# A change to a kernel

A Trainium2 kernel in Tile for eight cores. Each change is traced through the code before it is run; then its result is given, and at the end why.

## The inputs

From the reference program:

~~~python
D_MODEL = 1024
BATCH = 1
SEQ = 2048
DEPTH = 1
N_MEM = 256
HEAD_DIM = 64
SB_HEADS = 6
DSA_HEADS = 6
MEM_HEADS = 4
SB_W = SB_HEADS * HEAD_DIM
DSA_W = DSA_HEADS * HEAD_DIM
MEM_W = MEM_HEADS * HEAD_DIM
MIX_W = SB_W + DSA_W + MEM_W
KV_RANK = 128
IDX_HEADS = 8
IDX_DIM = 32
TOPK_MAX = 256
N_BUCKETS = 32
MAX_DISTANCE = 128
BLOCK_Q = 128
RMS_EPS = 1e-6
IN_SPLITS = (SB_W, SB_W, SB_W, SB_W,
             DSA_W, KV_RANK, DSA_W, IDX_HEADS * IDX_DIM, IDX_DIM, IDX_HEADS,
             MEM_W, MEM_W)
IN_COLS = sum(IN_SPLITS)
kernel_name = "hymba_sb_dsa_mem_hybrid"
_drawn_inputs = setup_float32
def setup_float32(seed: int = 0) -> dict:
    key = jax.random.key(0)
    ks = jax.random.split(key, 12)
    f32 = jnp.float32
    x = jax.random.normal(ks[0], (BATCH, SEQ, D_MODEL), f32)
    mem = jax.random.normal(ks[1], (BATCH, N_MEM, D_MODEL), f32)
    pre_norm_g = 1.0 + 0.05 * jax.random.normal(ks[2], (DEPTH, D_MODEL), f32)
    post_norm_g = 1.0 + 0.05 * jax.random.normal(ks[3], (DEPTH, D_MODEL), f32)
    w_in = jax.random.normal(ks[4], (DEPTH, D_MODEL, IN_COLS), f32) * D_MODEL ** -0.5
    w_uk = jax.random.normal(ks[5], (DEPTH, KV_RANK, DSA_HEADS, HEAD_DIM), f32) * KV_RANK ** -0.5
    w_uv = jax.random.normal(ks[6], (DEPTH, KV_RANK, DSA_HEADS, HEAD_DIM), f32) * KV_RANK ** -0.5
    kv_norm_g = 1.0 + 0.05 * jax.random.normal(ks[7], (DEPTH, KV_RANK), f32)
    w_mem_kv = jax.random.normal(ks[8], (DEPTH, D_MODEL, 2 * MEM_W), f32) * D_MODEL ** -0.5
    w_out = jax.random.normal(ks[9], (DEPTH, MIX_W, D_MODEL), f32) * MIX_W ** -0.5
    rel_bias = 0.5 * jax.random.normal(ks[10], (N_BUCKETS, DSA_HEADS), f32)
    return {"x": x, "mem": mem, "pre_norm_g": pre_norm_g, "post_norm_g": post_norm_g,
            "w_in": w_in, "w_uk": w_uk, "w_uv": w_uv, "kv_norm_g": kv_norm_g,
            "w_mem_kv": w_mem_kv, "w_out": w_out, "rel_bias": rel_bias}
def setup_float32(seed=0):
    import zlib
    import numpy as np
    out = dict(_drawn_inputs(seed))
    spreads = {}
    factors = {'kv_norm_g': 4.053}
    for name, (base, spread) in spreads.items():
        noise = np.random.default_rng([zlib.crc32(name.encode()), seed]).standard_normal(out[name].shape)
        drawn = base * np.exp(spread * noise) if base else spread * noise
        out[name] = __import__('jax').numpy.asarray(drawn.astype(out[name].dtype))
    for name, factor in factors.items():
        out[name] = (out[name] * factor).astype(out[name].dtype)
    return out
def setup_inputs():
    return {k: jnp.asarray(v).astype(jnp.bfloat16) for k, v in setup_float32(0).items()}
~~~

## The kernel

This version passes the check below. Parts that the changes do not touch are left out, as marked.

~~~python
import contextlib
import math
import numpy as np
import ml_dtypes
import concourse.bass as bass
import concourse.tile as tile
from concourse import mybir
from concourse.alu_op_type import AluOpType as A
AF = mybir.ActivationFunctionType
F32 = mybir.dt.float32
BF = mybir.dt.bfloat16
FH = mybir.dt.float16
FR = mybir.dt.float32r
PSUM = bass.MemoryType.PSUM
DRAM = bass.MemoryType.DRAM
ET = mybir.EngineType
D = 1024
S = 2048
NQ = 256
HD = 64
EPS = 1e-6
TOPK = 256
N_COARSE = 7
N_FINE = 10
C_SBQ, C_SBK, C_SBV, C_SBG = 0, 384, 768, 1152
C_DQ, C_CKV, C_DG, C_IQ, C_IK, C_IW, C_MQ, C_MG = 1536, 1920, 2048, 2432, 2688, 2720, 2728, 2984
NCOL = 3240
def input_shard_spec():
    return {"w_mem_kv": (None, None, ("core_a", "core_b", "hbm"))}
def _bucket(n):
    n = np.maximum(n, 0)
    nf = np.maximum(n, 1).astype(np.float32)
    large = 16 + (np.log(nf / np.float32(16)) / np.float32(math.log(8.0)) * np.float32(16)).astype(np.int32)
    return np.where(n < 16, n, np.minimum(large, 31))
def _consts():
    bf = ml_dtypes.bfloat16
    p = np.arange(128)
    ident = np.eye(128, dtype=np.float32)
    tri = -(p[:, None] >= p[None, :]).astype(np.float32)
    sel = np.zeros((128, 16), np.float32)
    sel[p, p % 16] = 1.0
    hl = ((p % 32) >= 16).astype(np.float32)[:, None]
# ... lines 43 to 65 left out
def kernel(tc, ins, outs):
# ... lines 67 to 76 left out
    for j in range(16):
        noff.append(noff[-1] + nn[j])
    NT = noff[16]
    pid = nc.sync.partition_id()
    evs = [0]
    def evac(out_, in_, scale=None):
        evs[0] += 1
        if evs[0] % 2:
            if scale is None:
                return nc.vector.tensor_copy(out_, in_)
            else:
                return nc.vector.tensor_scalar(out_, in_, scale, None, A.mult)
        else:
            return nc.scalar.activation(out_, in_, AF.Copy, scale=1.0 if scale is None else scale)
    def held(on, f, *args, **kw):
        one = f(*args, **kw)
        for o in on if isinstance(on, list) else [on]:
            tc.add_manual_dep(one.ins, o.ins.name, mybir.DependencyInfo(
                mybir.DependencyClass.Sync, mybir.DependencyReason.DATA), reason="held")
        return one
    stack = contextlib.ExitStack()
    with stack:
        per = stack.enter_context(tc.tile_pool(name="per", bufs=1))
        tmp = stack.enter_context(tc.tile_pool(name="tmp", bufs=2))
        rl = stack.enter_context(tc.tile_pool(name="rl", bufs=6))
        ov = stack.enter_context(tc.tile_pool(name="ov", bufs=1))
        ps = stack.enter_context(tc.tile_pool(name="ps", bufs=1, space=PSUM))
        def bank(shape, dt, nm, b):
            return ps.tile(shape, dt, name=nm, offset=2048 * b)
        MSG = 768 + 256 + 256 + 256 + 128
        com = per.tile([128, 336], BF, name="com")
        core = per.tile([128, 1056], BF, name="core")
        Qa = per.tile([128, 6, 256], BF, name="Qa")
        msgall = per.tile([128, 8, MSG], BF, name="msgall")
        qlat = per.tile([128, 6, 256], BF, name="qlat")
        mqT = per.tile([128, 2, 256], BF, name="mqT")
        gate = per.tile([128, 8, 256], BF, name="gate")
        mix = per.tile([128, 8, 256], BF, name="mix")
        iq4 = per.tile([128, 4, 8, 16], FR, name="iq4")
        identh = per.tile([128, 128], FH, name="identh")
        Wall = per.tile([128, 16, 32], FH, name="Wall")
        Dt = per.tile([128, 6, 32], BF, name="Dt")
        ones = per.tile([128, 64], BF, name="ones")
        zer = per.tile([128, 512], BF, name="zer")
        wuv = per.tile([128, 6, 64], BF, name="wuv")
        rstd = per.tile([128, 4], F32, name="rstd")
        mhalf = per.tile([128, 1], F32, name="mhalf")
        kvg = per.tile([128, 2], F32, name="kvg")
        hl = per.tile([128, 1], F32, name="hl")
        preg = per.tile([128, 8], BF, name="preg")
        pregf = per.tile([128, 8], F32, name="pregf")
        kvgb = per.tile([128, 1], BF, name="kvgb")
        rb = per.tile([32, 6], BF, name="rb")
        rb31 = per.tile([32, 6], BF, name="rb31")
        rbd = per.tile([32, 6], BF, name="rbd")
        ss = per.tile([128, 4], F32, name="ss")
        css = per.tile([128, 2], F32, name="css")
        am = per.tile([128, 8], F32, name="am")
        ident, tri, selc = com[:, 0:128], com[:, 128:256], com[:, 256:272]
        Mq, sbm, sb01 = core[:, 0:1024], core[:, 1024:1040], core[:, 1040:1056]
        ejb = com[:, 288:336]
        o_ = [0]
        def place(nbytes):
            a = o_[0]
            o_[0] += (nbytes + 31) // 32 * 32
            return a
        O_WQ = place(32768)
        O_WK = place(14336)
        O_WI = place(4736)
        O_XKT = place(4096)
        O_XQ = place(4096)
        O_MEM = place(4096)
        O_MT = place(4096)
        O_WM = place(2048)
        O_MSG = place(3328)
        O_KT = place(1536)
        O_IK = place(1024)
        place(256)
        O_XQT = place(4096)
        O_WU = place(4096)
        O_KE = place(12288)
        O_KO = place(12288)
        O_IKA = place(8192)
        O_S = place(12288)
        O_SB = place(6144)
        O_J = place(6144)
        def ovt(shape, dt, nm, off):
            return ov.tile(shape, dt, name=nm, offset=off)
        wq = ovt([128, 8, 2048], BF, "wq", O_WQ)
        wk = ovt([128, 8, 896], BF, "wk", O_WK)
        wi_ = ovt([128, 8, 296], BF, "wi_", O_WI)
        xkT = ovt([128, 8, 256], FH, "xkT", O_XKT)
        xq = ovt([128, 2, 1024], BF, "xq", O_XQ)
        xqT = ovt([128, 8, 256], FH, "xqT", O_XQT)
# ... lines 171 to 173 left out
        msg = ovt([128, MSG], BF, "msg", O_MSG)
# ... lines 175 to 179 left out
        KE = ovt([128, 3, 2048], BF, "KE", O_KE)
        KO = ovt([128, 3, 2048], BF, "KO", O_KO)
        ikall = ovt([128, 8, 256], FR, "ikall", O_IKA)
        xk = ovt([128, 2, 1024], BF, "xk", O_S)
        jks = [ovt([128, 1024], BF, f"jk{i}", O_J + 2048 + 2048 * i) for i in range(2)]
# ... lines 185 to 210 left out
        nc.vector.memset(Wall[:].rearrange("p g m -> p (g m)").bitcast(F32), 0.0)
        nc.vector.memset(Qa[:].rearrange("p h q -> p (h q)").bitcast(F32), 0.0)
        nc.vector.tensor_copy(hl[:], com[:, 272:273])
        nc.vector.tensor_copy(pregf[:], preg[:])
        lastn = [None, None]
        def normT(src, i0, xt):
            for a in range(2):
                jk = jks[a]
                nc.scalar.activation(jk[:], src[:, a, :], AF.Square, accum_out=ss[:, i0 + a:i0 + a + 1])
                ms = tmp.tile([128, 1], F32, tag="ms", name="ms")
                nc.vector.tensor_scalar(ms[:], ss[:, i0 + a:i0 + a + 1], 1.0 / D, EPS, A.mult, A.add)
                lastn[0] = nc.gpsimd.tensor_tensor(rstd[:, i0 + a:i0 + a + 1], ms[:], mhalf[:, 0:1], A.pow)
                xn = xns[a]
                nc.vector.tensor_scalar(xn[:], src[:, a, :], rstd[:, i0 + a:i0 + a + 1], None, A.mult)
                pt = bank([128, 8, 128], FH, "pt", 2 + a)
                for k in range(8):
                    nc.tensor.transpose(pt[:, k, :], xn[:, k * 128:(k + 1) * 128], identh[:])
                lastn[1] = nc.vector.tensor_tensor(
                    xt[:, :, a * 128:(a + 1) * 128], pt[:],
                    pregf[:].unsqueeze(2).broadcast_to([128, 8, 128]), A.mult)
        pai = [0]
        def pa(early=0):
            pai[0] += 1
            b = (pai[0] % 2, (0, 1, 4, 5, 6, 7)[pai[0] % 6], 2)[early]
            return bank([128, 512], F32, f"pa{pai[0]}", b)
        def projT(xt, lhs, outp):
            for k in range(8):
                nc.tensor.matmul(outp, lhs(k), xt[:, k, :], start=(k == 0), stop=(k == 7))
        normT(xk, 0, xkT)
        nc.gpsimd.tensor_copy(wxk[:].rearrange("p k (c d) -> p k c d", c=4),
                              wi_[:, :, 256:288].unsqueeze(2).broadcast_to([128, 8, 4, 32]))
        pk = pa(True)
        projT(xkT, lambda k: wxk[:, k, :], pk[:, 0:256])
        e_ik = evac(ik[:], pk[:, 0:256])
        held(e_ik, nc.sync.dma_start, wq[:, :, 0:384], wi[:, :, C_SBQ:C_SBK])
        held(e_ik, nc.sync.dma_start, core[:], core_d[bass.ds(pid, 1), :, :].rearrange("a p c -> p (a c)"))
        normT(xq, 2, xqT)
        nc.gpsimd.tensor_copy(wxw[:].rearrange("p k (h q) -> p k h q", q=16),
                              wi_[:, :, 288:296].unsqueeze(3).broadcast_to([128, 8, 8, 16]))
        with tc.issue_after(lastn[0].ins):
            for T_, t, r in ((KE, 0, 96), (KE, 2, 96), (KE, 1, 64), (KO, 0, 32), (KO, 2, 32), (KO, 1, 0)):
                nc.gpsimd.memset(T_[r:r + 32, t, :].bitcast(F32), 0.0)
        with tc.issue_after(lastn[1].ins):
            for T_, t, r in ((KE, 1, 96), (KE, 2, 64), (KO, 0, 0), (KO, 1, 32), (KO, 2, 0)):
                nc.vector.tensor_copy(T_[r:r + 32, t, :], KE[64:96, 0, :])
        for i in range(2):
            pk = pa(True)
            projT(xqT, lambda k: wi_[:, k, 128 * i:128 * i + 128], pk[:, 0:256])
            pv4 = pk[:, 0:256].rearrange("p (g r q) -> p g r q", r=4, q=16)
            for hh in range(4):
# ... lines 261 to 267 left out
        pk = pa(True)
# ... lines 269 to 271 left out
        pk = pa(True)
# ... lines 273 to 280 left out
        for t in range(3):
            pk = pa(True)
            projT(xkT, lambda k: wk[:, k, 128 * t:128 * t + 128], pk[:, 0:256])
            e_kt = evac(kT[:, t, :], pk[:, 0:256])
        held(e_kt, nc.sync.dma_start, wq[:, :, 768:1152], wi[:, :, C_DQ:C_CKV])
        held(e_kt, nc.sync.dma_start, wuk[:], ins["w_uk"][0].rearrange("r h d -> r (h d)"))
        held(e_kt, nc.sync.dma_start, wuvr[:], ins["w_uv"][0].rearrange("r h d -> r (h d)"))
        held(e_kt, nc.sync.dma_start, kvgb[:], ins["kv_norm_g"][0].rearrange("(p o) -> p o", o=1),
                          allow_slow_non_contiguous=True)
        held(e_kt, nc.sync.dma_start, wq[:, :, 1536:2048], wi[:, :, C_MQ:NCOL])
        held(e_kt, nc.sync.dma_start, wq[:, :, 384:768], wi[:, :, C_SBG:C_DQ])
        held(e_kt, nc.sync.dma_start, wq[:, :, 1152:1536], wi[:, :, C_DG:C_IQ])
        with tc.collective(replica_groups=groups,
                           shared_outs=[ikall[:], KE[0:64, :, :], KO[64:128, :, :], msgall[:]], sems=4) as cc:
# ... lines 295 to 300 left out
            cc.wait_inc(s0, n0, acquire=[ikall[:]])
            cc.wait_inc(s1, n1, acquire=[KE[0:64, :, :]])
            cc.wait_inc(s2, n2, acquire=[KO[64:128, :, :]])
            mV = msg[:, 0:768].rearrange("p (a c) -> p a c", a=2)
            mC = msg[:, 768:1024].rearrange("p (a c) -> p a c", a=2)
            mCT = msg[:, 1024:1280]
            mMT = msg[:, 1280:1536]
            for a in range(2):
                pk = pa(True)
                for k in range(8):
                    nc.tensor.matmul(pk[:], xkT[:, k, a * 128:(a + 1) * 128], wk[:, k, 384:896],
                                     start=(k == 0), stop=(k == 7))
                evac(mV[:, a, :], pk[:, 0:384])
                jk = jks[a]
                nc.scalar.activation(jk[:, 0:128], pk[:, 384:512], AF.Square, accum_out=css[:, a:a + 1])
                ms = tmp.tile([128, 1], F32, tag="ms", name="ms")
                nc.vector.tensor_scalar(ms[:], css[:, a:a + 1], 1.0 / 128, EPS, A.mult, A.add)
                rs = tmp.tile([128, 1], F32, tag="rs", name="rs")
                nc.gpsimd.tensor_tensor(rs[:], ms[:], mhalf[:, 0:1], A.pow)
                nc.vector.tensor_scalar(mC[:, a, :], pk[:, 384:512], rs[:], None, A.mult)
            pt = bank([128, 8, 128], BF, "ptc", 2)
            for a in range(2):
                nc.tensor.transpose(pt[:, a, :], mC[:, a, :], ident)
            nc.vector.tensor_copy(mCT, pt[:, 0:2, :].rearrange("p a c -> p (a c)"))
            for t in range(3):
                pk = pa(2)
                projT(xqT, lambda k: wq[:, k, 128 * t:128 * t + 128], pk[:, 0:256])
                nc.vector.tensor_scalar(Qa[0:64, 2 * t, :], pk[0:64, 0:256], 0.125, None, A.mult)
                nc.scalar.activation(Qa[64:128, 2 * t + 1, :], pk[64:128, 0:256], AF.Copy, scale=0.125)
            s_t = [ovt([128, 1024], F32, "s0", O_S), ovt([128, 2048], F32, "s1", O_S + 4096)]
            sb_t = [ovt([128, 1024], BF, "sb0", O_SB), ovt([128, 2048], BF, "sb1", O_SB + 2048)]
            pdi = [0]
            def scores(qt, kc, ci):
                sps = bank([128, 512], F32, f"sps{ci}", (3, 0)[ci % 2])
                full = 128 * (8 * qt + 1) >= 512 * (kc + 1)
                if not full:
                    nc.tensor.matmul(sps[:], zer[:, 0:128], zer[:, 0:512], start=True, stop=False,
                                     skip_group_check=True)
                for gb in range(2):
                    rts = []
                    for r in range(4):
                        g = qt * 8 + gb * 4 + r
                        lim = min(512, 128 * (g + 1) - 512 * kc)
                        if lim <= 0:
                            continue
                        pdi[0] += 1
                        pd = bank([128, 512], F32, f"pd{pdi[0]}", (4, 5, 6, 7, 1)[pdi[0] % 5])
                        rhs = ikall[32 * r:32 * r + 32, 2 * kc:2 * kc + 2, :].rearrange("p a k -> p (a k)")
                        nc.tensor.matmul(pd[:, 0:lim], iq4[32 * r:32 * r + 32, g // 4, :, :].rearrange("p h q -> p (h q)"),
                                         rhs[:, 0:lim], start=True, stop=True, tile_position=(32 * r, 0))
                        rt = rl.tile([128, 512], FH, tag="rt", name="rt")
                        if pdi[0] % 5 in (0, 2):
                            ev = nc.vector.tensor_scalar(rt[:, 0:lim], pd[:, 0:lim], 0.0, None, A.max)
                        else:
                            ev = nc.scalar.activation(rt[:, 0:lim], pd[:, 0:lim], AF.Relu)
                        rts.append((g, r, lim, rt, ev))
                    for g, r, lim, rt, ev in rts:
                        held([x[4] for x in rts], nc.tensor.matmul, sps[32 * r:32 * r + 32, 0:lim], Wall[:, g, :], rt[:, 0:lim],
                                         start=(full and gb == 0), stop=False, skip_group_check=True,
                                         tile_position=(0, 32 * r))
                nc.vector.tensor_reduce(am[:, ci:ci + 1], sps[:], mybir.AxisListType.X, A.max,
                                        apply_absolute_value=True)
                dst = s_t[qt][:, kc * 512:kc * 512 + 512]
                kk = kc - 2 * qt
                if kk >= 0:
                    nc.vector.tensor_tensor(dst, sps[:], Mq[:, kk * 512:kk * 512 + 512], A.add)
                else:
                    nc.scalar.activation(dst, sps[:], AF.Copy)
                nc.scalar.activation(sb_t[qt][:, kc * 512:kc * 512 + 512], dst, AF.Copy)
            for ci, (qt, kc) in enumerate(((0, 0), (0, 1), (1, 0), (1, 1), (1, 2), (1, 3))):
                scores(qt, kc, ci)
            for a in range(2):
                pt = bank([128, 8, 128], BF, f"ptm{a}", 2)
                for k in range(8):
                    nc.tensor.transpose(pt[:, k, :], memx[:, a, k * 128:(k + 1) * 128], ident)
                nc.scalar.activation(mT[:, :, a * 128:(a + 1) * 128], pt[:], AF.Copy)
            nc.gpsimd.tensor_copy(wm[:, :, 1, :], wm[:, :, 0, :])
            pk = pa(True)
            projT(mT, lambda k: wm[:, k, :, :].rearrange("p a c -> p (a c)"), pk[:, 0:256])
            evac(mMT, pk[:, 0:256])
            pk = pa(True)
            for a in range(2):
                for k in range(8):
                    nc.tensor.matmul(pk[:, a * 64:a * 64 + 64], mT[:, k, a * 128:(a + 1) * 128], wm[:, k, 0, :],
                                     start=(k == 0), stop=(k == 7))
            e_msg = evac(msg[:, 1536:1664], pk[:, 0:128])
            n3 = cc.remote_dma_broadcast_einops(msgall[:], msg[:], remote_sem=s3, repeat="R p k -> S p R k")
            cc.wait_inc(s3, n3, acquire=[msgall[:]])
        def KQ(h):
            return (KE if h % 2 == 0 else KO), h // 2, 64 * (h % 2)
        def Vk(j, c0, c1):
            return msgall[:, j // 2, (j % 2) * 384 + c0:(j % 2) * 384 + c1]
        SP = ovt([128, 6, NT], BF, "SP", O_WK)
        for j in range(16):
            n, o = nn[j], noff[j]
            for e in range(2):
                pz = bank([128, 3, 256], F32, f"pza{e}", 4 + 2 * e)
                for t in range(3):
                    h = 2 * t + e
                    K, tt, r = KQ(h)
                    nc.tensor.matmul(pz[:, t, 0:n], K[:, tt, j * 128:(j + 1) * 128], Qa[:, h, 16 * j:256],
                                     start=True, stop=True, skip_group_check=True)
                spv = SP[:].rearrange("p (t e) n -> p t e n", e=2)[:, :, e, o:o + n]
                last_sp = nc.scalar.activation(spv, pz[:, :, 0:n], AF.Softplus)
            nc.gpsimd.tensor_tensor(SP[:, :, o:o + 16], SP[:, :, o:o + 16],
                                    sb01.unsqueeze(1).broadcast_to([128, 6, 16]), A.mult)
        tc_after = tc.issue_after(last_sp.ins)
        nc.vector.tensor_copy(kvg[:, 0:1], kvgb[:])
        nc.vector.tensor_scalar(kvg[:, 1:2], kvg[:, 0:1], 0.125, None, A.mult)
        nc.vector.tensor_scalar(wuv[:].rearrange("p h d -> p (h d)"), wuvr[:], kvg[:, 0:1], None, A.mult)
        pt = bank([128, 8, 128], BF, "ptu", 2)
        for t in range(3):
            nc.tensor.transpose(pt[:, t, :], wuk[:, t * 128:(t + 1) * 128], ident)
        nc.vector.tensor_copy(wukT[:], pt[:, 0:3, :])
        for t in range(3):
            pk = pa(2)
            projT(xqT, lambda k: wq[:, k, 768 + 128 * t:768 + 128 * t + 128], pk[:, 0:256])
            dq = tmp.tile([128, 256], BF, tag="dq", name="dq")
            evac(dq[:], pk[:, 0:256])
            for e in range(2):
                pq = pa(2)
                nc.tensor.matmul(pq[:, 0:256], wukT[64 * e:64 * e + 64, t, :], dq[64 * e:64 * e + 64, :],
                                 start=True, stop=True)
                nc.vector.tensor_scalar(qlat[:, 2 * t + e, :], pq[:, 0:256], kvg[:, 1:2], None, A.mult)
        for t in range(2):
            pk = pa(2)
            projT(xqT, lambda k: wq[:, k, 1536 + 128 * t:1536 + 128 * t + 128], pk[:, 0:256])
            evac(mqT[:, t, :], pk[:, 0:256], scale=0.125)
        with tc_after:
            pc = bank([128, 2, 256], F32, "pc", 3)
            pos = {0: (2, 0), 2: (3, 0), 1: (0, 0), 3: (1, 0), 4: (2, 1), 5: (0, 1)}
            started = set()
            for j in range(16):
                n, o = nn[j], noff[j]
                for h in range(6):
                    c, s = pos[h]
                    held(last_sp, nc.tensor.matmul, pc[32 * c:32 * c + 32, s, 16 * j:256],
                         ejb[:, 16 - j:48 - j], SP[:, h, o:o + n],
                         start=(c not in started), stop=False, skip_group_check=True,
                         tile_position=(0, 32 * c))
                    started.add(c)
            for h in range(6):
                c, s = pos[h]
                sl = slice(32 * c, 32 * c + 32)
                th = tmp.tile([128, 256], BF, tag="th", name="th")
                nc.vector.tensor_copy(th[sl, :], pc[sl, s, :])
                t2 = tmp.tile([128, 256], BF, tag="t2", name="t2")
                nc.vector.tensor_scalar(t2[sl, :], th[sl, :], hl[sl, :], None, A.mult)
                nc.vector.tensor_tensor(Qa[sl, h, :], pc[sl, s, :], t2[sl, :], A.subtract)
            sm = per.tile([128, 64], F32, name="sm")
            sc = iter(range(64))
            def col():
                i = next(sc)
                return sm[:, i:i + 1]
            L = [1024, 2048]
            junk = [ovt([128, 1024], BF, "junk0", O_J), ovt([128, 2048], BF, "junk1", O_J + 2048)]
            sh_t = [ovt([128, 1024], FH, "sh0", O_SB), ovt([128, 2048], FH, "sh1", O_SB + 2048)]
            W, mid, cnt, stp, hw, rhw, nb, midf = [[col() for _ in range(2)] for _ in range(8)]
            for q in range(2):
                a0, a1 = (0, 2) if q == 0 else (2, 6)
                nc.vector.tensor_reduce(W[q], am[:, a0:a1], mybir.AxisListType.X, A.max)
                nc.vector.tensor_scalar(W[q], W[q], 1.0001, 1e-20, A.mult, A.add)
                nc.vector.memset(mid[q], 0.0)
                nc.vector.memset(midf[q], 1.02)
            def step(q, src, m, width, last):
                nc.vector.tensor_scalar(junk[q][:], src, m, 0.0, A.is_ge, A.add, accum_out=cnt[q])
                nc.vector.tensor_scalar(stp[q], cnt[q], float(TOPK), 1.0 if last else 0.5, A.is_ge, A.subtract)
                nc.vector.scalar_tensor_tensor(m, stp[q], width, m, A.mult, A.add)
            wid = per.tile([128, 2, N_COARSE], F32, name="wid")
            for q in range(2):
                for i in range(N_COARSE):
                    nc.vector.tensor_scalar(wid[:, q, i:i + 1], W[q], 0.5 ** i, None, A.mult)
                nc.vector.tensor_scalar(hw[q], W[q], 0.5 ** N_COARSE + 0.5 ** 8.9, None, A.mult)
                nc.vector.reciprocal(rhw[q], hw[q])
# ... lines 475 to 484 left out
            for t in (6, 7, 0, 1, 2, 3, 4, 5):
# ... lines 486 to 488 left out
                tg = tmp.tile([128, 256], F32, tag="tg", name="tg")
# ... lines 490 to 492 left out
            for m in range(2):
                pl = bank([128, 4, 256], F32, "plm", 0)
                for h in range(4):
                    r = 64 * (h % 2)
                    nc.tensor.matmul(pl[:, 2 * (h % 2) + h // 2, :],
                                     msgall[r:r + 64, h, 1280 + m * 128:1280 + m * 128 + 128],
                                     mqT[r:r + 64, h // 2, :], start=True, stop=True, skip_group_check=True)
                nc.scalar.activation(pm_[:, m, :, :], pl[:], AF.Exp)
            po2 = bank([128, 2, 256], F32, "po2", 2)
            ls2 = bank([128, 2, 256], F32, "ls2", 3)
            sto = set()
            for m in range(2):
                for h in range(4):
                    e = h % 2
                    vv = msgall[:, 4 + h, 1536 + m * 64:1536 + m * 64 + 64]
                    nc.tensor.matmul(po2[64 * e:64 * e + 64, h // 2, :], vv, pm_[:, m, 2 * (h % 2) + h // 2, :],
                                     start=(e not in sto), stop=False, skip_group_check=True)
                    nc.tensor.matmul(ls2[64 * e:64 * e + 64, h // 2, :], ones[:], pm_[:, m, 2 * (h % 2) + h // 2, :],
                                     start=(e not in sto), stop=False, skip_group_check=True)
                    sto.add(e)
            rl2 = ovt([128, 2, 256], F32, "rl2", O_IKA + 4096)
            nc.vector.reciprocal(rl2[:], ls2[:])
            nc.vector.scalar_tensor_tensor(rl2[:], rl2[:], 0.5, gate[:, 6:8, :], A.mult, A.mult)
            nc.vector.tensor_tensor(mix[:, 6:8, :], po2[:], rl2[:], A.mult)
            po = bank([128, 3, 256], F32, "po", 0)
            stp_ = set()
            for j in range(16):
                n, o = nn[j], noff[j]
                for e in range(2):
                    pz = bank([128, 3, 256], F32, f"pzb{e}", 4 + 2 * e)
                    for t in range(3):
                        h = 2 * t + e
                        K, tt, r = KQ(h)
                        nc.tensor.matmul(pz[:, t, 0:n], K[:, tt, j * 128:(j + 1) * 128], Qa[:, h, 16 * j:256],
                                         start=(t != 1), stop=False, skip_group_check=True)
                    for t in range(3):
                        h = 2 * t + e
                        nc.tensor.matmul(pz[:, t, 0:n], tri, SP[:, h, o:o + n], start=False, stop=True,
                                         skip_group_check=True)
                    spv = SP[:].rearrange("p (t e) n -> p t e n", e=2)[:, :, e, o:o + n]
                    last_b = nc.scalar.activation(spv, pz[:, :, 0:n], AF.Exp)
                nc.vector.tensor_tensor(SP[:, :, o:o + 16], SP[:, :, o:o + 16],
                                        sbm.unsqueeze(1).broadcast_to([128, 6, 16]), A.min)
            for j in range(16):
                n, o = nn[j], noff[j]
                for t in range(3):
                    for e in range(2):
                        h = 2 * t + e
                        key = (t // 2, e)
                        held(last_b, nc.tensor.matmul, po[64 * e:64 * e + 64, t, 16 * j:256],
                                         Vk(j, 64 * h, 64 * h + 64), SP[:, h, o:o + n], start=(key not in stp_), stop=False,
                                         skip_group_check=True)
                        stp_.add(key)
            for t in range(3):
                nc.vector.scalar_tensor_tensor(mix[:, t, :], po[:, t, :], 0.5, gate[:, t, :], A.mult, A.mult)
            PP = ovt([128, 6, NT], BF, "PP", O_WQ)
            for j in range(16):
                n, o = nn[j], noff[j]
                nbw = min(32, n)
                cT = msgall[:, j // 2, 1024 + (j % 2) * 128:1024 + (j % 2) * 128 + 128]
                for u in range(2):
                    pl = bank([128, 3, 256], F32, f"pl{u}", 4 + 2 * u)
                    for i in range(3):
                        nc.tensor.matmul(pl[:, i, 0:n], cT, qlat[:, 3 * u + i, 16 * j:256],
                                         start=(i != 1), stop=False, skip_group_check=True)
                    nc.tensor.matmul(pl[:, 0:2, 0:nbw], ident, Dt[:, 3 * u:3 * u + 2, 0:nbw],
                                     start=False, stop=True, skip_group_check=True)
                    nc.tensor.matmul(pl[:, 2, 0:nbw], ident, Dt[:, 3 * u + 2, 0:nbw],
                                     start=False, stop=True, skip_group_check=True)
                    nc.scalar.activation(PP[:, 3 * u:3 * u + 3, o:o + n], pl[:, :, 0:n], AF.Exp)
            wo = ovt([128, 8, 1024], BF, "wo", O_MEM)
            nc.sync.dma_start(wo[:], ins["w_out"][0].rearrange("(k p) c -> p k c", p=128))
            postg = ovt([128, 1024], BF, "postg", O_WQ + 26112)
            nc.sync.dma_start(postg[:], ins["post_norm_g"][0:1, :].partition_broadcast(128))
            xq2 = ovt([128, 2, 1024], BF, "xq2", O_WQ + 28160)
            nc.sync.dma_start(xq2[:], xs[:, bass.ds(pid, 1), :].rearrange("(a p) e d -> p a (e d)", p=128))
            maskT = ovt([128, 16, 256], BF, "maskT", O_XQT)
            yb = ovt([128, 2, 1024], BF, "yb", O_SB)
            yall = ovt([128, 2, 8, 1024], BF, "yall", O_KE)
            ppv = PP[:]
            for q in range(2):
                nc.vector.tensor_scalar(junk[q][:], sh_t[q][:], midf[q], None, A.is_ge)
                for b in range(q + 1):
                    pm = bank([128, 8, 128], BF, "pm", 2 + b)
                    for jj in range(8):
                        j = b * 8 + jj
                        nc.tensor.transpose(pm[:, jj, :], junk[q][:, j * 128:(j + 1) * 128], ident)
                    for e in range(2):
                        evac(maskT[:, b * 8:b * 8 + 8, q * 128 + 64 * e:q * 128 + 64 * e + 64]
                             .rearrange("p j (r c) -> p j r c", c=16),
                             pm[:].rearrange("p j (r e c) -> p j r e c", e=2, c=16)[:, :, :, e, :])
            for q in range(2):
# ... lines 585 to 629 left out
                s1 = tmp.tile([128, 1], F32, tag="ms", name="s1")
                nc.scalar.activation(jk[:], py[:], AF.Square, accum_out=s1[:])
                s1b = tmp.tile([128, 1], F32, tag="s1b", name="s1b")
                nc.vector.tensor_scalar(s1b[:], s1[:], 1.0 / D, EPS, A.mult, A.add)
                s2 = tmp.tile([128, 1], F32, tag="rs", name="s2")
# ... lines 635 to 646 left out
~~~

## The check

Each version is built for the chip and then run in the instruction-level simulator with its race detector on. The run must end, and the outputs must be finite and agree with the reference within bounds. A version can fail by a data race, a semaphore race, a deadlock, NaN or inf, wrong values, a read of memory that it has not written, or a refusal by the build. The simulator fills memory that was never written with NaN and refuses most reads of bytes that still belong to an earlier tile. Tile gives a tile its slot at its first write; tiles of one tag take their slots in the order in which the code first writes them, while other ready work may be reordered; a deadlock over slots is found when the kernel is built.

## Change 1, to the kernel above

~~~diff
--- before.py
+++ after.py
@@ -98,7 +98,7 @@
     with stack:
         per = stack.enter_context(tc.tile_pool(name="per", bufs=1))
         tmp = stack.enter_context(tc.tile_pool(name="tmp", bufs=2))
-        rl = stack.enter_context(tc.tile_pool(name="rl", bufs=6))
+        rl = stack.enter_context(tc.tile_pool(name="rl", bufs=8))
         ov = stack.enter_context(tc.tile_pool(name="ov", bufs=1))
         ps = stack.enter_context(tc.tile_pool(name="ps", bufs=1, space=PSUM))
         def bank(shape, dt, nm, b):
@@ -231,8 +231,11 @@
         pai = [0]
         def pa(early=0):
             pai[0] += 1
-            b = (pai[0] % 2, (0, 1, 4, 5, 6, 7)[pai[0] % 6], 2)[early]
+            b = (pai[0] % 3, (0, 1, 4, 5, 6, 7)[pai[0] % 6])[early]
             return bank([128, 512], F32, f"pa{pai[0]}", b)
+        def nb3():
+            pai[0] += 1
+            return pai[0] % 3
         def projT(xt, lhs, outp):
             for k in range(8):
                 nc.tensor.matmul(outp, lhs(k), xt[:, k, :], start=(k == 0), stop=(k == 7))
@@ -301,37 +304,11 @@
             cc.wait_inc(s0, n0, acquire=[ikall[:]])
             cc.wait_inc(s1, n1, acquire=[KE[0:64, :, :]])
             cc.wait_inc(s2, n2, acquire=[KO[64:128, :, :]])
-            mV = msg[:, 0:768].rearrange("p (a c) -> p a c", a=2)
-            mC = msg[:, 768:1024].rearrange("p (a c) -> p a c", a=2)
-            mCT = msg[:, 1024:1280]
-            mMT = msg[:, 1280:1536]
-            for a in range(2):
-                pk = pa(True)
-                for k in range(8):
-                    nc.tensor.matmul(pk[:], xkT[:, k, a * 128:(a + 1) * 128], wk[:, k, 384:896],
-                                     start=(k == 0), stop=(k == 7))
-                evac(mV[:, a, :], pk[:, 0:384])
-                jk = jks[a]
-                nc.scalar.activation(jk[:, 0:128], pk[:, 384:512], AF.Square, accum_out=css[:, a:a + 1])
-                ms = tmp.tile([128, 1], F32, tag="ms", name="ms")
-                nc.vector.tensor_scalar(ms[:], css[:, a:a + 1], 1.0 / 128, EPS, A.mult, A.add)
-                rs = tmp.tile([128, 1], F32, tag="rs", name="rs")
-                nc.gpsimd.tensor_tensor(rs[:], ms[:], mhalf[:, 0:1], A.pow)
-                nc.vector.tensor_scalar(mC[:, a, :], pk[:, 384:512], rs[:], None, A.mult)
-            pt = bank([128, 8, 128], BF, "ptc", 2)
-            for a in range(2):
-                nc.tensor.transpose(pt[:, a, :], mC[:, a, :], ident)
-            nc.vector.tensor_copy(mCT, pt[:, 0:2, :].rearrange("p a c -> p (a c)"))
-            for t in range(3):
-                pk = pa(2)
-                projT(xqT, lambda k: wq[:, k, 128 * t:128 * t + 128], pk[:, 0:256])
-                nc.vector.tensor_scalar(Qa[0:64, 2 * t, :], pk[0:64, 0:256], 0.125, None, A.mult)
-                nc.scalar.activation(Qa[64:128, 2 * t + 1, :], pk[64:128, 0:256], AF.Copy, scale=0.125)
             s_t = [ovt([128, 1024], F32, "s0", O_S), ovt([128, 2048], F32, "s1", O_S + 4096)]
             sb_t = [ovt([128, 1024], BF, "sb0", O_SB), ovt([128, 2048], BF, "sb1", O_SB + 2048)]
             pdi = [0]
             def scores(qt, kc, ci):
-                sps = bank([128, 512], F32, f"sps{ci}", (3, 0)[ci % 2])
+                sps = bank([128, 512], F32, f"sps{ci}", 3)
                 full = 128 * (8 * qt + 1) >= 512 * (kc + 1)
                 if not full:
                     nc.tensor.matmul(sps[:], zer[:, 0:128], zer[:, 0:512], start=True, stop=False,
@@ -344,7 +321,7 @@
                         if lim <= 0:
                             continue
                         pdi[0] += 1
-                        pd = bank([128, 512], F32, f"pd{pdi[0]}", (4, 5, 6, 7, 1)[pdi[0] % 5])
+                        pd = bank([128, 512], F32, f"pd{pdi[0]}", 4 + pdi[0] % 4)
                         rhs = ikall[32 * r:32 * r + 32, 2 * kc:2 * kc + 2, :].rearrange("p a k -> p (a k)")
                         nc.tensor.matmul(pd[:, 0:lim], iq4[32 * r:32 * r + 32, g // 4, :, :].rearrange("p h q -> p (h q)"),
                                          rhs[:, 0:lim], start=True, stop=True, tile_position=(32 * r, 0))
@@ -369,16 +346,42 @@
                 nc.scalar.activation(sb_t[qt][:, kc * 512:kc * 512 + 512], dst, AF.Copy)
             for ci, (qt, kc) in enumerate(((0, 0), (0, 1), (1, 0), (1, 1), (1, 2), (1, 3))):
                 scores(qt, kc, ci)
+            mV = msg[:, 0:768].rearrange("p (a c) -> p a c", a=2)
+            mC = msg[:, 768:1024].rearrange("p (a c) -> p a c", a=2)
+            mCT = msg[:, 1024:1280]
+            mMT = msg[:, 1280:1536]
             for a in range(2):
-                pt = bank([128, 8, 128], BF, f"ptm{a}", 2)
+                pk = pa()
+                for k in range(8):
+                    nc.tensor.matmul(pk[:], xkT[:, k, a * 128:(a + 1) * 128], wk[:, k, 384:896],
+                                     start=(k == 0), stop=(k == 7))
+                evac(mV[:, a, :], pk[:, 0:384])
+                jk = jks[a]
+                nc.scalar.activation(jk[:, 0:128], pk[:, 384:512], AF.Square, accum_out=css[:, a:a + 1])
+                ms = tmp.tile([128, 1], F32, tag="ms", name="ms")
+                nc.vector.tensor_scalar(ms[:], css[:, a:a + 1], 1.0 / 128, EPS, A.mult, A.add)
+                rs = tmp.tile([128, 1], F32, tag="rs", name="rs")
+                nc.gpsimd.tensor_tensor(rs[:], ms[:], mhalf[:, 0:1], A.pow)
+                nc.vector.tensor_scalar(mC[:, a, :], pk[:, 384:512], rs[:], None, A.mult)
+            pt = bank([128, 8, 128], BF, "ptc", nb3())
+            for a in range(2):
+                nc.tensor.transpose(pt[:, a, :], mC[:, a, :], ident)
+            nc.vector.tensor_copy(mCT, pt[:, 0:2, :].rearrange("p a c -> p (a c)"))
+            for t in range(3):
+                pk = pa()
+                projT(xqT, lambda k: wq[:, k, 128 * t:128 * t + 128], pk[:, 0:256])
+                nc.vector.tensor_scalar(Qa[0:64, 2 * t, :], pk[0:64, 0:256], 0.125, None, A.mult)
+                nc.scalar.activation(Qa[64:128, 2 * t + 1, :], pk[64:128, 0:256], AF.Copy, scale=0.125)
+            for a in range(2):
+                pt = bank([128, 8, 128], BF, f"ptm{a}", nb3())
                 for k in range(8):
                     nc.tensor.transpose(pt[:, k, :], memx[:, a, k * 128:(k + 1) * 128], ident)
                 nc.scalar.activation(mT[:, :, a * 128:(a + 1) * 128], pt[:], AF.Copy)
             nc.gpsimd.tensor_copy(wm[:, :, 1, :], wm[:, :, 0, :])
-            pk = pa(True)
+            pk = pa()
             projT(mT, lambda k: wm[:, k, :, :].rearrange("p a c -> p (a c)"), pk[:, 0:256])
             evac(mMT, pk[:, 0:256])
-            pk = pa(True)
+            pk = pa()
             for a in range(2):
                 for k in range(8):
                     nc.tensor.matmul(pk[:, a * 64:a * 64 + 64], mT[:, k, a * 128:(a + 1) * 128], wm[:, k, 0, :],
@@ -391,39 +394,42 @@
         def Vk(j, c0, c1):
             return msgall[:, j // 2, (j % 2) * 384 + c0:(j % 2) * 384 + c1]
         SP = ovt([128, 6, NT], BF, "SP", O_WK)
+        last_sp = []
         for j in range(16):
             n, o = nn[j], noff[j]
-            for e in range(2):
-                pz = bank([128, 3, 256], F32, f"pza{e}", 4 + 2 * e)
-                for t in range(3):
+            for t in range(3):
+                u = 3 * j + t
+                pz = bank([128, 2, 256], F32, f"pza{u}", 4 + u % 4)
+                for e in range(2):
                     h = 2 * t + e
                     K, tt, r = KQ(h)
-                    nc.tensor.matmul(pz[:, t, 0:n], K[:, tt, j * 128:(j + 1) * 128], Qa[:, h, 16 * j:256],
-                                     start=True, stop=True, skip_group_check=True)
-                spv = SP[:].rearrange("p (t e) n -> p t e n", e=2)[:, :, e, o:o + n]
-                last_sp = nc.scalar.activation(spv, pz[:, :, 0:n], AF.Softplus)
+                    nc.tensor.matmul(pz[:, e, 0:n], K[:, tt, j * 128:(j + 1) * 128], Qa[:, h, 16 * j:256],
+                                     start=(e == 0), stop=(e == 1), skip_group_check=True)
+                last_sp.append(nc.scalar.activation(SP[:, 2 * t:2 * t + 2, o:o + n], pz[:, :, 0:n], AF.Softplus))
             nc.gpsimd.tensor_tensor(SP[:, :, o:o + 16], SP[:, :, o:o + 16],
                                     sb01.unsqueeze(1).broadcast_to([128, 6, 16]), A.mult)
-        tc_after = tc.issue_after(last_sp.ins)
+        tc_after = contextlib.ExitStack()
+        for one in last_sp[-4:]:
+            tc_after.enter_context(tc.issue_after(one.ins))
         nc.vector.tensor_copy(kvg[:, 0:1], kvgb[:])
         nc.vector.tensor_scalar(kvg[:, 1:2], kvg[:, 0:1], 0.125, None, A.mult)
         nc.vector.tensor_scalar(wuv[:].rearrange("p h d -> p (h d)"), wuvr[:], kvg[:, 0:1], None, A.mult)
-        pt = bank([128, 8, 128], BF, "ptu", 2)
+        pt = bank([128, 8, 128], BF, "ptu", nb3())
         for t in range(3):
             nc.tensor.transpose(pt[:, t, :], wuk[:, t * 128:(t + 1) * 128], ident)
         nc.vector.tensor_copy(wukT[:], pt[:, 0:3, :])
         for t in range(3):
-            pk = pa(2)
+            pk = pa()
             projT(xqT, lambda k: wq[:, k, 768 + 128 * t:768 + 128 * t + 128], pk[:, 0:256])
             dq = tmp.tile([128, 256], BF, tag="dq", name="dq")
             evac(dq[:], pk[:, 0:256])
             for e in range(2):
-                pq = pa(2)
+                pq = pa()
                 nc.tensor.matmul(pq[:, 0:256], wukT[64 * e:64 * e + 64, t, :], dq[64 * e:64 * e + 64, :],
                                  start=True, stop=True)
                 nc.vector.tensor_scalar(qlat[:, 2 * t + e, :], pq[:, 0:256], kvg[:, 1:2], None, A.mult)
         for t in range(2):
-            pk = pa(2)
+            pk = pa()
             projT(xqT, lambda k: wq[:, k, 1536 + 128 * t:1536 + 128 * t + 128], pk[:, 0:256])
             evac(mqT[:, t, :], pk[:, 0:256], scale=0.125)
         with tc_after:
@@ -434,19 +440,21 @@
                 n, o = nn[j], noff[j]
                 for h in range(6):
                     c, s = pos[h]
-                    held(last_sp, nc.tensor.matmul, pc[32 * c:32 * c + 32, s, 16 * j:256],
+                    held(last_sp[-4:], nc.tensor.matmul, pc[32 * c:32 * c + 32, s, 16 * j:256],
                          ejb[:, 16 - j:48 - j], SP[:, h, o:o + n],
                          start=(c not in started), stop=False, skip_group_check=True,
                          tile_position=(0, 32 * c))
                     started.add(c)
+            ths = []
+            for s in range(2):
+                th = tmp.tile([128, 256], BF, tag="th", name="th")
+                for r0, r1 in ((0, 128),) if s == 0 else ((0, 32), (64, 96)):
+                    nc.scalar.activation(th[r0:r1, :], pc[r0:r1, s, :], AF.Copy, scale=hl[r0:r1, :])
+                ths.append(th)
             for h in range(6):
                 c, s = pos[h]
                 sl = slice(32 * c, 32 * c + 32)
-                th = tmp.tile([128, 256], BF, tag="th", name="th")
-                nc.vector.tensor_copy(th[sl, :], pc[sl, s, :])
-                t2 = tmp.tile([128, 256], BF, tag="t2", name="t2")
-                nc.vector.tensor_scalar(t2[sl, :], th[sl, :], hl[sl, :], None, A.mult)
-                nc.vector.tensor_tensor(Qa[sl, h, :], pc[sl, s, :], t2[sl, :], A.subtract)
+                nc.vector.tensor_tensor(Qa[sl, h, :], pc[sl, s, :], ths[s][sl, :], A.subtract)
             sm = per.tile([128, 64], F32, name="sm")
             sc = iter(range(64))
             def col():
@@ -518,19 +526,17 @@
             stp_ = set()
             for j in range(16):
                 n, o = nn[j], noff[j]
-                for e in range(2):
-                    pz = bank([128, 3, 256], F32, f"pzb{e}", 4 + 2 * e)
-                    for t in range(3):
+                for t in range(3):
+                    u = 3 * j + t
+                    pz = bank([128, 2, 256], F32, f"pzb{u}", 4 + u % 4)
+                    for e in range(2):
                         h = 2 * t + e
                         K, tt, r = KQ(h)
-                        nc.tensor.matmul(pz[:, t, 0:n], K[:, tt, j * 128:(j + 1) * 128], Qa[:, h, 16 * j:256],
-                                         start=(t != 1), stop=False, skip_group_check=True)
-                    for t in range(3):
-                        h = 2 * t + e
-                        nc.tensor.matmul(pz[:, t, 0:n], tri, SP[:, h, o:o + n], start=False, stop=True,
-                                         skip_group_check=True)
-                    spv = SP[:].rearrange("p (t e) n -> p t e n", e=2)[:, :, e, o:o + n]
-                    last_b = nc.scalar.activation(spv, pz[:, :, 0:n], AF.Exp)
+                        nc.tensor.matmul(pz[:, e, 0:n], K[:, tt, j * 128:(j + 1) * 128], Qa[:, h, 16 * j:256],
+                                         start=(e == 0), stop=False, skip_group_check=True)
+                    nc.tensor.matmul(pz[:, :, 0:n], tri, SP[:, 2 * t:2 * t + 2, o:o + n], start=False, stop=True,
+                                     skip_group_check=True)
+                    last_b = nc.scalar.activation(SP[:, 2 * t:2 * t + 2, o:o + n], pz[:, :, 0:n], AF.Exp)
                 nc.vector.tensor_tensor(SP[:, :, o:o + 16], SP[:, :, o:o + 16],
                                         sbm.unsqueeze(1).broadcast_to([128, 6, 16]), A.min)
             for j in range(16):
@@ -550,16 +556,14 @@
                 n, o = nn[j], noff[j]
                 nbw = min(32, n)
                 cT = msgall[:, j // 2, 1024 + (j % 2) * 128:1024 + (j % 2) * 128 + 128]
-                for u in range(2):
-                    pl = bank([128, 3, 256], F32, f"pl{u}", 4 + 2 * u)
-                    for i in range(3):
-                        nc.tensor.matmul(pl[:, i, 0:n], cT, qlat[:, 3 * u + i, 16 * j:256],
-                                         start=(i != 1), stop=False, skip_group_check=True)
-                    nc.tensor.matmul(pl[:, 0:2, 0:nbw], ident, Dt[:, 3 * u:3 * u + 2, 0:nbw],
+                for i in range(3):
+                    u = 3 * j + i
+                    pl = bank([128, 2, 256], F32, f"pl{u}", 4 + u % 4)
+                    nc.tensor.matmul(pl[:, :, 0:n], cT, qlat[:, 2 * i:2 * i + 2, 16 * j:256],
+                                     start=True, stop=False, skip_group_check=True)
+                    nc.tensor.matmul(pl[:, :, 0:nbw], ident, Dt[:, 2 * i:2 * i + 2, 0:nbw],
                                      start=False, stop=True, skip_group_check=True)
-                    nc.tensor.matmul(pl[:, 2, 0:nbw], ident, Dt[:, 3 * u + 2, 0:nbw],
-                                     start=False, stop=True, skip_group_check=True)
-                    nc.scalar.activation(PP[:, 3 * u:3 * u + 3, o:o + n], pl[:, :, 0:n], AF.Exp)
+                    nc.scalar.activation(PP[:, 2 * i:2 * i + 2, o:o + n], pl[:, :, 0:n], AF.Exp)
             wo = ovt([128, 8, 1024], BF, "wo", O_MEM)
             nc.sync.dma_start(wo[:], ins["w_out"][0].rearrange("(k p) c -> p k c", p=128))
             postg = ovt([128, 1024], BF, "postg", O_WQ + 26112)
~~~

### Trace

1. Hunks in order.
 - `rl` goes from 6 to 8 slots.
 - `pa` loses entry 2, and entry 0 becomes `pai % 3` (banks 0–2). `nb3` is new.
 - The msg/Qa block moves from before `scores` to after it, on banks 0–2.
 - `sps` uses bank 3 only, and `pd` uses banks 4–7.
 - `ptm`, `ptc`, `ptu` and later `pk` tiles use banks 0–2.
 - Pass one: `pza{u}` is one bank, 4 + u%4, and `last_sp` becomes a list.
 - `tc_after` becomes an ExitStack of four `issue_after` contexts.
 - The `th` split is done by two ACT copies, and `t2` is gone.
 - Pass two (`pzb{u}`) and the latent scores (`pl{u}`) handle head pairs in one bank.

2. Space. `rt` is 512 × 2 = 1024 B, so `rl` grows by 2048 B; dropping tag `t2` (2 × 512 B) gives back 1024 B. Printed areas: `ov` 141952, `per` about 51136, `tmp` about 4288, `rl` 8192, in all about 205568 B. The Trainium skill's SBUF page gives about 208 KiB usable (212992 B). Unseen `tmp` tags are not counted, but the net growth is only 1024 B.

3. Does any call still ask for entry 2 of `pa`'s two-entry tuple? Every printed `pa(2)` became `pa()`; `pa(True)` still selects the six-bank entry. Lines 261–280, 475–492 and 585–629 are partly left out and stay undecided. `nb3` and `pa` share one counter, so successive calls rotate: with counter c they take c%3, (c+1)%3, (c+2)%3.

4. Scores banks. Per `gb`, at most four `pd` tiles are made, in four different banks of 4–7, and the `held` second-stage matmuls wait for all evacuations of that half. Call 5 reuses call 1's bank only after `ev` of call 1 has released it. Can this cycle? `ev` needs only an `rt` slot; eight slots hold both halves, and the first half's slots free once its matmuls into `sps` run. `sps{ci+1}` waits in bank 3 for the `tensor_reduce` and the `dst` read of `sps{ci}`, which need nothing later. Row tiles r = 0..3 write different banks while in flight, so the row-tile collision does not arise. No cycle appears.

5. Moved block: do its bytes survive the scores? It reads `xkT`, `wk`, `xqT`, `wq` and writes `msg`, `css`, `jks`, `Qa`. The scores write `s_t` in `O_S`, `sb_t` in `O_SB`, and `am`, `rt`. `jks` lies at `O_J + 2048` onward, outside both areas. `SP` at `O_WK` takes 6 × 2176 × 2 = 26112 B over wk, wi_, xkT and part of xq, but its first write is traced after the block, so it waits for those releases. `mV`, `mC`, `mCT`, `mMT` are now bound after `scores`, which does not use them; `mMT` is bound before `evac(mMT, ...)`. All writes of `msg` still precede `remote_dma_broadcast_einops(msgall[:], msg[:], ...)`, and the `wait_inc` calls keep their counts. The semaphores are untouched.

6. PSUM in that block: `pk` [128,512] F32 fills one bank. `evac`, the Square and the `mC` multiply read it from ACT and DVE, and Tile serializes same-bank access within a tile. `ptc` and `ptm` are 8 × 128 × 2 = 2048 B, one bank. Banks 0–2 are apart from 3 and 4–7, so the block may overlap the scores.

7. `pza`. At j = 0, n = 256: e = 0 writes columns 0–255 with `start=True`; e = 1 writes 256–511 with `start=(e == 0)`, so False. Does e = 1 add to old data? The Trainium skill's PSUM page says a first matmul clears the bits of the whole bank over the quadrants written; M = 128 covers all four, so e = 1 finds its bits clear and overwrites. The pair is kept in queue order by the bank-level dependency, and matmuls complete in program order. At j = 8, n = 128, only columns 0–127 and 256–383 are written and read. At j = 15, n = 16, u = 45..47 use banks 5, 6, 7. Destination `SP[:, 2 * t:2 * t + 2, o:o + n]` matches [128,2,n] and heads 2t, 2t+1. The `sb01` multiply follows all three activations by its data dependency.

8. `tc_after`. `enter_context` enters at once, so the ordering now covers the `kvg`, `wukT`, `dq` and `mqT` code as well, earlier than the old `with`. Does that close a loop? Only ACT instructions gain edges to the last four Softplus. Those need `K`, `Qa` and banks 4–7, while the delayed evacuations hold banks 0–2 and `dq` slots. `Qa` at that stage comes from the moved block, already traced. `with tc_after:` later closes all four contexts. No path leads back.

9. `pc` split. `held(last_sp[-4:], ...)` accepts a list. Positions with s = 0 are c = 2, 0, 3, 1: all 128 rows. With s = 1, c = 2 and 0: rows 64–95 and 0–31, exactly `((0, 32), (64, 96))`. Rows 32–63 and 96–127 of the second `th` are never read. Both tiles live at once, filling the two `th` slots. Values: formerly bf16(pc) × hl; now bf16(pc × hl). Step 1's `hl` is a column of com; its construction `((p % 32) >= 16)` is printed as 0 or 1, so the results agree. An ACTIVATE scale may be a [P,1] pointer per the skill's ScalarE page, and `hl` is F32 in SBUF. The subtraction takes one PSUM input and one SBUF input, which is legal.

10. `pzb`. After the pair as in step 7, tri writes `pz[:, :, 0:n]` with moving `SP[:, 2 * t:2 * t + 2, o:o + n]`: at most 2 × 256 = 512 columns, one bank, all bits set, so it adds. Exp then overwrites the same `SP` slice after tri has read it. At j = 15 the shape is [128,2,16]. `last_b` is the last Exp, and the reads of `SP` by `po` have their own dependencies. `po` is 3072 B in banks 0–1, clear of 4–7.

11. `pl{u}`. One matmul over `qlat[:, 2 * i:2 * i + 2, 16 * j:256]` with `start=True` writes both heads; then `ident` with `Dt[:, 2 * i:2 * i + 2, 0:nbw]` adds on a subset: nbw is 32 up to j = 14 and 16 at j = 15. Heads 0..5 are all covered by i = 0..2, and `PP` uses the same indices. Names `pl0`..`pl47` differ from `plm`.

12. Late banks: `plm` takes 0–1, `po2` 2, `ls2` 3, `pm` 2–3. Earlier `pa` tiles, now including bank 2, are released by evacuations that do not depend on these. `ls2` waits for `pc`, whose readers are the ACT copies and six subtractions, before it in the code.

13. No fault is found. The riskiest new access is the e = 1 matmul without start into a shared bank, closed by `start=(e == 0)` on a 128-row output that clears the entire bank. Remaining doubt lies in left-out `pa` calls and in four nested `issue_after` contexts. The forecast is a pass.

Verdict before the run: it passes the check (chance of passing: 85 in 100).

### Result

The version passed the check.

## Why change 1 passed

A near version read memory that it had not written, or went out of bounds:

~~~text
concourse.bass_interp.WorkerFailure: Worker process crashed during simulation: 1 (exit code 1), 2 (exit code 1), 3 (exit code 1), 4 (exit code 1), 5 (exit code 1), 6 (exit code 1), 7 (exit code 1), 8 (exit code 1)
Worker 1 raised RuntimeError: Attempt to read data for psum tensor pc_1056 (id: 129) accessed memory that's potentially conflicting with
- sps5_623 (line 105, id: 54)
(The other workers' errors are in this exception's `raised`, and on stderr.)
~~~

From that version to this one:

~~~diff
--- before.py
+++ after.py
@@ -448,7 +448,7 @@
             ths = []
             for s in range(2):
-                m = 128 if s == 0 else 96
                 th = tmp.tile([128, 256], BF, tag="th", name="th")
-                nc.scalar.activation(th[0:m, :], pc[0:m, s, :], AF.Copy, scale=hl[0:m, :])
+                for r0, r1 in ((0, 128),) if s == 0 else ((0, 32), (64, 96)):
+                    nc.scalar.activation(th[r0:r1, :], pc[r0:r1, s, :], AF.Copy, scale=hl[r0:r1, :])
                 ths.append(th)
             for h in range(6):
~~~

The near version broke at the new ACT copy of `pc`. Bank 3 holds `sps{ci}` and afterwards `pc`, and `pc` is written only partly. `pos` sends heads 2, 0, 3 and 1 to s = 0 at c = 3, 2, 1 and 0, so all 128 rows are filled there. At s = 1 only heads 4 (c = 2) and 5 (c = 0) write, that is rows 64–95 and 0–31. Rows 32–63 and 96–127 of that half keep the bytes of `sps5`, a [128, 512] F32 tile that filled the bank.

The line that keeps it right is `((0, 128),) if s == 0 else ((0, 32), (64, 96))`. The near version read `pc[0:m, s, :]` with m = 96 at s = 1, which adds rows 32–63. Its message names both tiles: the read for `pc` touched memory of `sps5`. It does not name the instruction, but that copy is the only differing read of `pc`.

The deciding rule, from the stated check and the message, is that the simulator refuses most reads of bytes still belonging to an earlier tile, this copy's read of `pc` among them. Before the change, `th[sl, :]` was copied from `pc[sl, s, :]` for each head, so only written rows were read. In the near version the subtractions would not use rows 32–63 of the s = 1 `th`; its effect on a chip was not run.

The trace in hindsight. The forecast was right. Step 9 decided it: it derived the written rows at s = 1 and matched them to the copy's ranges.

Step 1 is false in "two ACT copies": there are three, one at s = 0 and two at s = 1. Step 9 is false in "Step 1's `hl`": step 1 does not mention `hl`, which `nc.vector.tensor_copy(hl[:], com[:, 272:273])` fills. That column 272 holds the constant rests on left-out lines, as does the width n = 256 − 16j, which the printed slices imply and step 5 uses in its 2176 without saying so. Step 12 misleads in "now including bank 2": entry 2 of the old `pa` already gave bank 2, and the printed `pa(2)` calls used it.

Step 13 called the e = 1 matmul the riskiest access; the near version failed instead at the `pc` copy. The pass settles, for this build and simulator, the doubts about left-out `pa` calls and the four `issue_after` contexts.

To carry over. When per-head PSUM copies are merged into wider ones, list the partitions written in each column half of the tile and check that every merged read stays inside them, since a reused bank's unwritten rows still belong to the earlier tile.
